# A change to a kernel

A Trainium2 kernel in raw Bass. Each change is traced through the code before it is run; then its result is given, and at the end why.

## The inputs

From the reference program:

~~~python
D_MODEL = 2048
BATCH = 1
SEQ = 256
DEPTH = 2
RET_HEAD_DIM = 256
RET_HEADS = (D_MODEL // 2) // RET_HEAD_DIM
RET_WIDTH = RET_HEADS * RET_HEAD_DIM
RET_CHUNK = 128
POOL_WINDOWS = (2, 4, 8, 16)
POOL_WIDTH = D_MODEL - RET_WIDTH
POOL_GROUP = POOL_WIDTH // len(POOL_WINDOWS)
EVEN_IN = 4 * RET_WIDTH + POOL_WIDTH
ATTN_HEAD_DIM = 64
ATTN_Q_HEADS = D_MODEL // ATTN_HEAD_DIM
ATTN_KV_HEADS = ATTN_Q_HEADS // 8
ATTN_GROUP = ATTN_Q_HEADS // ATTN_KV_HEADS
ATTN_Q_WIDTH = ATTN_Q_HEADS * ATTN_HEAD_DIM
ATTN_KV_WIDTH = ATTN_KV_HEADS * ATTN_HEAD_DIM
ODD_IN = ATTN_Q_WIDTH + 2 * ATTN_KV_WIDTH
WINDOW = 128
ATTN_BLOCK = 128
D_FF = 5632
CONV_WIDTH = 3
N_EVEN = (DEPTH + 1) // 2
N_ODD = DEPTH // 2
DEEPNORM_ALPHA = (2 * DEPTH) ** 0.25
DEEPNORM_BETA = (8 * DEPTH) ** -0.25
LN_EPS = 1e-5
kernel_name = 'hybrid_retention_pool_swa_sink_convffn'
_drawn_inputs = setup_inputs
def setup_inputs(seed: int = 0) -> dict:
    key = jax.random.key(seed)
    ks = jax.random.split(key, 16)
    def nrm(k, shape, scale):
        return jax.random.normal(k, shape, jnp.float32) * scale
    return {
        'x': nrm(ks[0], (BATCH, SEQ, D_MODEL), 1.0),
        'ln_gain': 1.0 + nrm(ks[1], (DEPTH, 2, D_MODEL), 0.02),
        'ln_bias': nrm(ks[2], (DEPTH, 2, D_MODEL), 0.02),
        'even_w_in': nrm(ks[3], (N_EVEN, D_MODEL, EVEN_IN), D_MODEL ** -0.5),
        'pool_w': nrm(ks[4], (N_EVEN, len(POOL_WINDOWS), POOL_GROUP, POOL_GROUP), POOL_GROUP ** -0.5),
        'pool_scale': 1.0 + nrm(ks[5], (N_EVEN, POOL_WIDTH), 0.1),
        'even_w_out': nrm(ks[6], (N_EVEN, D_MODEL, D_MODEL), DEEPNORM_BETA * D_MODEL ** -0.5),
        'attn_w_qkv': nrm(ks[7], (N_ODD, D_MODEL, ODD_IN), D_MODEL ** -0.5),
        'attn_b_qkv': nrm(ks[8], (N_ODD, ODD_IN), 0.02),
        'attn_sinks': nrm(ks[9], (N_ODD, ATTN_Q_HEADS), 0.5),
        'attn_w_out': nrm(ks[10], (N_ODD, ATTN_Q_WIDTH, D_MODEL), DEEPNORM_BETA * ATTN_Q_WIDTH ** -0.5),
        'ffn_w_in': nrm(ks[11], (DEPTH, D_MODEL, 2 * D_FF), D_MODEL ** -0.5),
        'ffn_conv_w': nrm(ks[12], (DEPTH, CONV_WIDTH, 2 * D_FF), CONV_WIDTH ** -0.5),
        'ffn_conv_b': nrm(ks[13], (DEPTH, 2 * D_FF), 0.02),
        'ffn_w_out': nrm(ks[14], (DEPTH, D_FF, D_MODEL), DEEPNORM_BETA * D_FF ** -0.5),
    }
def setup_inputs(seed=0):
    import zlib
    import numpy as np
    out = dict(_drawn_inputs(seed))
    spreads = {}
    factors = {'attn_b_qkv': 8.0, 'attn_sinks': 5.103, 'ffn_conv_b': 6.075}
    for name, (base, spread) in spreads.items():
        noise = np.random.default_rng([zlib.crc32(name.encode()), seed]).standard_normal(out[name].shape)
        drawn = base * np.exp(spread * noise) if base else spread * noise
        out[name] = jnp.asarray(drawn.astype(out[name].dtype))
    for name, factor in factors.items():
        out[name] = (out[name] * factor).astype(out[name].dtype)
    return out
~~~

## The kernel

This version passes the check below. Parts that the changes do not touch are left out, as marked.

~~~python
from contextlib import ExitStack
import numpy as np
import concourse.bass as bass
from concourse import mybir
F32 = mybir.dt.float32
F32R = mybir.dt.float32r
ALU = mybir.AluOpType
ACT = mybir.ActivationFunctionType
AX_X = mybir.AxisListType.X
P = 128
SEQ, D = 256, 2048
TOK = SEQ // P
KT = D // P
COLS = 512
GK = 4
KG = KT // GK
NCH = D // COLS
D_FF = 5632
FC = D_FF // COLS
FT = 2 * D_FF // P
TPC = COLS // P
CONV = 3
ALPHA = 4 ** 0.25
# ... lines 24 to 38 left out
HI_LEAD, LO_LEAD = 4, 3
# ... lines 40 to 49 left out
DUOS = FC // 2
PRODUCTS = 7
G_AT, V_AT, Q_AT, C_AT = [0] * FC, [0] * FC, [0] * DUOS, [0] * DUOS
# ... lines 53 to 57 left out
for chunk in (0, 1):
    place(G_AT, chunk, KG)
    place(V_AT, chunk, KG)
for duo in range(DUOS):
    place(G_AT, 2 * duo + 2, KG)
    place(V_AT, 2 * duo + 2, KG)
    place(Q_AT, duo, PRODUCTS)
    if 2 * duo + 3 < FC:
        place(G_AT, 2 * duo + 3, KG)
        place(V_AT, 2 * duo + 3, KG)
    place(C_AT, duo, KG)
# ... lines 69 to 78 left out
SUMS = {S_FFN[l] + Q_AT[p] + i: (i, 4 * (DUOS * l + p) + n)
        for l in range(2) for p in range(DUOS) for i, n in SUM_COUNTS.items()}
SLOT_OF = [s for s in range(S_END) if s not in SUMS or SUMS[s][0] == SUM_24]
LOAD_OF = {s: i for i, s in enumerate(SLOT_OF)}
FORMS = 8
X_11, X_21, D_3, X_12, X_22, D_1, D_2, D_4 = range(FORMS)
# ... lines 85 to 101 left out
TP_ODD = TP_FFN0 + 4 * FC
# ... lines 103 to 112 left out
def build_trunk(nc, x, ln_gain, ln_bias, even_w_in, pool_w, pool_scale, even_w_out, attn_w_qkv, attn_b_qkv,
# ... lines 114 to 122 left out
    with ExitStack() as ctx:
        sb = lambda name, shape, dt=F32: ctx.enter_context(nc.sbuf_tensor(name, shape, dt))
        sem = lambda name: ctx.enter_context(nc.semaphore(name))
# ... lines 126 to 133 left out
        gT = sb("gT", [P, TPC, 2 * SEQ], F32R)
        ident = sb("ident", [P, P])
        taps = sb("taps", [P, 8, FT])
# ... lines 137 to 146 left out
        with nc.sbuf_tensor("sum_lo", [P, 2, GK, COLS], F32R) as sum_lo:
            with nc.sbuf_tensor("front", [P, FRONT - 2 * D], F32):
                with nc.sbuf_tensor("forms", [P, FORMS - 2, TPC, 2, P], F32R) as forms:
# ... lines 150 to 170 left out
        prow, prow2 = rows[0:FT], rows2[0:18]
# ... lines 172 to 187 left out
        S = take(2, 2, 3 * P)
# ... lines 189 to 197 left out
        h = take(TPC, CONV - 1 + SEQ)
        conv_g = take(TPC, SEQ)
        gated = take(2, TPC, SEQ)
        diff = take(TPC, P)
# ... lines 202 to 227 left out
        added = sem("added")
# ... lines 229 to 239 left out
        proj_added = sem("proj_added")
        var_ready = sem("var_ready")
        std_ready = sem("std_ready")
        gain_ready = sem("gain_ready")
        gate_turned = sem("gate_turned")
# ... lines 245 to 250 stand in the diff
        g_ready = sem("g_ready")
        ffn_added = sem("ffn_added")
        summed = sem("summed")
        formed = sem("formed")
        form_hi = sem("form_hi")
        form_ready = sem("form_ready")
# ... lines 257 to 299 left out
        def form_at(f):
# ... lines 301 to 303 left out
            return flat.rearrange("p (t h n) -> p t h n", t=TPC, h=2)
        def form_value(f):
# ... lines 306 to 308 left out
            return gated[:, g, :, P * a:P * a + P]
        def ffn_counts(l):
            return S_FFN[l], TP_FFN[l], (2 * DUOS + NCH) * l
        @block.sync
        def _(sp):
# ... lines 314 to 329 left out
            def hidden(l, s, c, value):
                for kg in range(KG):
                    load(s + kg, w_ffn_in[l][:, GK * kg:GK * kg + GK, cols(c * COLS + value * D_FF)])
            def out_block(l, s, c, n):
                load(s, w_ffn_out[l][:, GK * c:GK * c + GK, cols(n * COLS)])
            def ffn(l):
                base = S_FFN[l]
                def chunk(c):
                    hidden(l, base + G_AT[c], c, 0)
                    hidden(l, base + V_AT[c], c, 1)
                chunk(0)
                chunk(1)
                for p in range(DUOS):
                    a, b = 2 * p, 2 * p + 1
                    chunk(a + 2)
                    q, s = base + Q_AT[p], base + C_AT[p]
# ... lines 346 to 349 left out
                    if b + 2 < FC:
# ... lines 351 to 353 left out
                for n in range(NCH):
                    if n == 2:
                        sp.wait_ge(used, base + Q_AT[DUOS - 1] + PRODUCTS)
                        load_params(2 * l + 1)
                    out_block(l, base + TAIL_AT + n, FC - 1, n)
# ... lines 359 to 380 left out
            for l in range(2):
                for k in range(CONV):
# ... lines 383 to 425 left out
        def _(pool):
# ... lines 427 to 431 left out
            for i, n in enumerate((2, 3)):
# ... lines 433 to 435 left out
                nc.gpsimd.tensor_tensor(xres[:, 0, c], xres[:, 0, c], lnp[:, 0, c], ALU.mult).then_inc(pool_step, 1)
                pool.wait_ge(pool_step, i + 1)
                nc.gpsimd.tensor_tensor(xres[:, 0, c], xres[:, 0, c], lnp[:, 1, c], ALU.add).then_inc(last_scaled, 1)
        @block.scalar
        def _(act):
# ... lines 441 to 469 left out
            def scale_gain(m):
                act.wait_ge(lnp_landed, 32 * (m + 1))
                nc.scalar.activation(lnp[:, 0], lnp[:, 0], ACT.Copy, scale=ALPHA).then_inc(gain_ready, 1)
# ... lines 473 to 491 left out
            def halves(n, bank, ended):
# ... lines 493 to 496 left out
                if n >= 2:
                    act.wait_ge(added, n - 1)
                nc.scalar.activation(half[:, n % 2], ps[:, bank:bank + 2, SEQ:2 * SEQ], ACT.Copy) \
                    .then_inc(half_out, 1)
            def ln_root(m, a):
                act.wait_ge(var_ready, 2 + TOK * m + a)
                nc.scalar.activation(rstd[:, a:a + 1], mean_var[:, a, 1:2], ACT.Sqrt, bias=ln_eps[:],
                                     scale=ALPHA ** 2).then_inc(std_ready, 1)
            for s, step in FIRST_STEPS:
                if step < GK:
                    high_piece(s, step)
                elif step >= 6:
# ... lines 509 to 512 left out
            for s in range(1, S_EVEN_OUT):
# ... lines 514 to 529 left out
                if s == PARAMS_AT + 1:
                    act.wait_ge(params_turned, 1)
                    for l in range(2):
                        nc.scalar.activation(taps[:, 4 * l:4 * l + 4],
                                             ps[:, 4 + l, 0:4 * FT].rearrange("p (t n) -> p t n", t=4), ACT.Copy) \
# ... lines 535 to 547 left out
                if 0 <= i < 2:
                    act.wait_ge(pool_mixed, i + 1)
                    for n in range(4 * i, 4 * i + 4):
                        nc.scalar.activation(poolT[:, n], ps[:, 4 + n // 2, SEQ * (n % 2):SEQ * (n % 2) + SEQ],
                                             ACT.Copy, scale=p_scale[:, n:n + 1]).then_inc(pool_out, 1)
# ... lines 553 to 564 left out
            def gelu(n, q):
                act.wait_ge(conv_done, n)
                nc.scalar.activation(conv_g[:, 2 * q:2 * q + 2], conv_g[:, 2 * q:2 * q + 2], ACT.Gelu) \
                    .then_inc(gelu_out, 1)
            def feed_forward(l):
                base, tp, _ = ffn_counts(l)
                gp = 2 * FC * l
                def kind_halves(c, value, bank, ended):
                    for q in range(2):
# ... lines 574 to 579 stand in the diff
                    elif f in (X_12, X_22):
                        act.wait_ge(gated_out, gp + 4 * p + 4)
                    else:
                        act.wait_ge(formed, 4 * (DUOS * l + p) + (D_3, D_1, D_2, D_4).index(f) + 1)
                    nc.scalar.activation(form_at(f)[:, :, 0], form_value(f), ACT.Copy).then_inc(form_hi, 1)
                def gated_high(q):
                    act.wait_ge(gated_out, gp + 2 * (FC - 1) + q + 1)
                    nc.scalar.activation(T[:, 2 * q:2 * q + 2, 0:SEQ], gated[:, 0, 2 * q:2 * q + 2], ACT.Copy) \
                        .then_inc(g_hi, 1)
                norm_fill(2 * l, base)
                for j in range(1, 8):
                    if j == 4:
                        act.wait_ge(used, base + 4)
                        act.wait_ge(added, tp)
                        for a in range(TOK):
                            nc.scalar.activation(tokens(tp + a), ps[:, a], ACT.Copy).then_inc(half_out, 1)
                    high(base + j + HI_LEAD)
                    if j == 5:
                        act.wait_ge(gate_turned, l + 1)
                        for q in range(2):
# ... lines 600 to 613 stand in the diff
                        chunk_gelu(1, j - 1)
                    if j == 2:
                        for f in (X_11, X_21, D_3):
                            form_high(0, f)
                for p in range(DUOS):
                    a, b, x = 2 * p + 2, 2 * p + 3, 4 * (p % 2)
                    y = 4 - x
# ... lines 621 to 626 stand in the diff
                                form_high(p, X_12)
                                form_high(p, X_22)
                            if j == 3:
                                for f in (D_1, D_2, D_4):
                                    form_high(p, f)
                    else:
                        for j in range(KG):
# ... lines 634 to 641 left out
                            if j == 1:
                                form_high(p, X_22)
                                form_high(p, D_1)
                            if j == 2:
                                form_high(p, D_2)
# ... lines 647 to 652 stand in the diff
                            chunk_gelu(a, j - 1)
                    kind_halves(a, 1, y, base + V_AT[a] + KG)
# ... lines 655 to 672 stand in the diff
                for j in range(KG + 2):
                    high(s + j + HI_LEAD)
                    if j in (1, 2):
                        gated_high(j - 1)
                    if j == 3:
                        scale_gain(2 * l + 1)
            feed_forward(0)
            def attention(s):
# ... lines 681 to 689 left out
                if 0 <= b < PAIRS:
                    act.wait_ge(att_max, b + 1)
                    for a in range(2):
                        for blk, (lo, n) in enumerate(((0, P), (P, 2 * P))):
                            nc.scalar.activation(S[:, b % 2, a, lo:lo + n], S[:, b % 2, a, lo:lo + n], ACT.Exp,
                                                 bias=nm[:, b, a, blk:blk + 1],
# ... lines 696 to 698 left out
            for s in range(S_ODD_IN + 1, S_FFN1 - 2):
                if s == S_ODD_IN + KG:
                    act.wait_ge(akv_ready, 1)
                    act.wait_ge(added, TP_ODD)
                    nc.scalar.activation(half[:, TP_ODD % 2], ps[:, 0:2, 0:SEQ], ACT.Copy).then_inc(half_out, 1)
                if s == S_ODD_IN + KG + 2:
                    act.wait_ge(added, TP_ODD + 1)
# ... lines 706 to 715 left out
            nc.scalar.activation(minus[:], ident[:], ACT.Copy, scale=-1.0).then_inc(act_step, 1)
            ln_root(3, 0)
            act.wait_ge(shift_ready, 1)
            for n in (2, 3):
                c = slice(COLS * n, COLS * n + COLS)
                nc.scalar.activation(xres[:, 0, c], xres[:, 0, c], ACT.Identity, bias=shift[:], scale=rstd[:, 0:1]) \
# ... lines 722 to 724 left out
            nc.scalar.activation(diag_mean[:], minus[:], ACT.Copy, scale=mean_var[:, 1, 0:1]).then_inc(mean_diag, 1)
            ln_root(3, 1)
            act.wait_ge(std_ready, 2 + TOK * 3 + 1)
            nc.scalar.activation(diag_std[:], ident[:], ACT.Copy, scale=rstd[:, 1:2]).then_inc(std_diag, 1)
            act.wait_ge(last_root, 1)
            act.wait_ge(last_mixed, 1)
            nc.scalar.activation(xres[:, 1, 0:COLS], ps[:, last_bank(0)], ACT.Copy, scale=last_rstd[:]) \
                .then_inc(last_quarter, 1)
        @block.vector
        def _(dve):
# ... lines 735 to 740 left out
            def low(s):
                if s >= S_END:
                    return
                dve.wait_ge(hi_ready, s + 1)
                vec.tensor_tensor(lo_at(s), raw_at(s), w_hi[:, s % RING].bitcast(F32),
                                  ALU.subtract).then_inc(lo_ready, 1)
# ... lines 747 to 765 left out
            def pair_sum(to, n, bank):
                dve.wait_ge(half_out, n + 1)
                vec.tensor_tensor(to, ps[:, bank:bank + 2, 0:SEQ], half[:, n % 2], ALU.add).then_inc(added, 1)
            def add_mixed(at, bank):
                return vec.scalar_tensor_tensor(at, ps[:, bank], 1.0 / ALPHA, at, ALU.mult, ALU.add)
            def add_chunk(n, bank, count_in, done=None):
                c = slice(COLS * n, COLS * n + COLS)
                add_mixed(xres[:, :, c], slice(bank, bank + 2)).then_inc(count_in, 1)
                if done is not None:
# ... lines 775 to 777 left out
            def add_half(a, n, bank, count_in=None):
                c = slice(COLS * n, COLS * n + COLS)
                ins = add_mixed(xres[:, a, c], bank)
                if count_in is None:
# ... lines 782 to 786 left out
            def center(a, c):
                return vec.scalar_tensor_tensor(xres[:, a, c], xres[:, a, c], mean_var[:, a, 0:1], lnp[:, 0, c],
                                                ALU.subtract, ALU.mult)
            def rescale(a, c):
                return vec.scalar_tensor_tensor(xres[:, a, c], xres[:, a, c], rstd[:, a:a + 1], lnp[:, 1, c],
                                                ALU.mult, ALU.add)
# ... lines 793 to 826 left out
            def second_half_norm(m, s):
# ... lines 828 to 832 left out
                low(s + 2)
# ... lines 834 to 837 left out
                low(s + 3)
                norm_low(m, 7)
            def projection_norm(m, bank, count_in, s):
                low(s + 1)
# ... lines 842 to 847 left out
            def pool_means(half_of):
                t0, edge = TPC * half_of, HALO + SEQ
                dve.wait_ge(added, 8 + 2 * half_of + 2)
                of, lag = uT[:, t0:t0 + TPC], 1
                for level in range(WINDOWS.index(WINDOWS[2 * half_of + 1]) + 1):
                    first = 2 if WINDOWS[2 * half_of] == lag else 0
                    to = sums[level % 2]
                    chain(vec.tensor_tensor(to[:, first:, 2 * lag - 1:edge], of[:, first:, 2 * lag - 1:edge],
                                            of[:, first:, lag - 1:edge - lag], ALU.add))
                    of, lag = to, 2 * lag
                for g in (2 * half_of, 2 * half_of + 1):
                    w, i = WINDOWS[g], 2 * (g % 2)
                    total = sums[g % 2][:, i:i + 2]
                    u, to = uT[:, 2 * g:2 * g + 2], pooledT[:, 2 * g:2 * g + 2]
                    vec.scalar_tensor_tensor(to[:, :, w - 1:], total[:, :, HALO + w - 1:], 1.0 / w, u[:, :, HALO + w - 1:],
                                             ALU.mult, ALU.subtract)
                    vec.memset(to[:, :, 0:1], 0.0)
                    if w > 2:
                        row = slice(HALO + 1, HALO + w - 1)
                        chain(vec.tensor_tensor(to[:, :, 1:w - 1], total[:, :, row],
                                                counts[:, g, 1:w - 1].unsqueeze(1).to_broadcast([P, 2, w - 2]),
                                                ALU.mult))
                        ins = vec.tensor_tensor(to[:, :, 1:w - 1], to[:, :, 1:w - 1], u[:, :, row], ALU.subtract)
# ... lines 871 to 873 left out
            for s, step in FIRST_STEPS:
                if step < GK:
                    low_piece(s, step)
                elif step >= 6:
# ... lines 878 to 880 left out
            low(KG)
            for s in range(1, S_EVEN_OUT):
                c, kg = divmod(s, KG)
                if kg == 0 and 1 <= c <= 4:
                    for q in range(2):
                        to = (qT, kT)[(c - 1) // 2]
                        t = TPC * ((c - 1) % 2) + 2 * q
                        pair_sum(to[:, t:t + 2], 2 * (c - 1) + q, 4 * ((c - 1) % 2) + 2 * q)
                if kg == 0 and c - 1 in U_CHUNKS:
                    for i, q in enumerate(U_HALVES[c - 1]):
                        t = TPC * (c - 7) + 2 * q
                        pair_sum(uT[:, t:t + 2, HALO:], 8 + 2 * (c - 7) + i, U_BANKS[c - 1][2 * q])
# ... lines 893 to 895 left out
                if 0 <= hd < RH:
# ... lines 897 to 899 left out
                    vec.tensor_tensor(probs[:, hd % 2], ps[:, ret_bank, 0:3 * P], dec[:, hd], ALU.mult) \
                        .then_inc(ret_probs, 1)
                if s > 1:
                    low(s + LO_LEAD)
                hd = s - (RET_AT + 2)
                if 0 <= hd < RH:
# ... lines 906 to 908 left out
                    if hd == RH - 1:
# ... lines 910 to 913 left out
                        vec.tensor_scalar(r_std[:], r_mv[:, :, 1:2], EPS, None, ALU.add).then_inc(var_ready, 1)
                if s == RET_AT + 7:
                    dve.wait_ge(std_ready, 1)
                    chain(vec.reciprocal(r_std[:], r_std[:]))
                    for hd in range(RH):
                        for a in range(TOK):
                            i = TOK * hd + a
                            yy = y_nat[:, a, RD * hd:RD * hd + RD]
                            ins = vec.tensor_scalar(yy, yy, r_mv[:, i, 0:1], r_std[:, i], ALU.subtract, ALU.mult)
                    chain(ins)
                if s == 4 * 9:
                    dve.wait_ge(vug_out, 3)
                    vec.tensor_tensor(y_nat[:, :, 0:COLS], y_nat[:, :, 0:COLS], silu_g[:, :, 0:COLS], ALU.mult) \
                        .then_inc(ret_gated, 1)
                    for blk in range(2):
                        vec.tensor_scalar(neg_sink[:, :, blk], sink_row[:], -1.0, None, ALU.mult)
# ... lines 930 to 937 left out
            vec.tensor_tensor(y_nat[:, :, COLS:RW], y_nat[:, :, COLS:RW], silu_g[:, :, COLS:RW], ALU.mult) \
# ... lines 939 to 941 left out
            for s in range(S_EVEN_OUT, S_FFN0 - 2):
# ... lines 943 to 945 left out
                    dve.wait_ge(used, s)
                    add_chunk(n, 2 * (n % 2), proj_added, n + 1)
                low(s + LO_LEAD)
            projection_norm(0, 2, (proj_added, NCH), S_FFN0)
            def feed_forward(l):
# ... lines 951 to 979 stand in the diff
                def gated_low(q):
                    dve.wait_ge(g_hi, 2 * l + q + 1)
                    vec.tensor_tensor(T[:, 2 * q:2 * q + 2, SEQ:2 * SEQ], gated[:, 0, 2 * q:2 * q + 2],
                                      T[:, 2 * q:2 * q + 2, 0:SEQ].bitcast(F32), ALU.subtract) \
                        .then_inc(g_ready, 1)
                def form_low(p, f):
                    dve.wait_ge(form_hi, FORMS * (DUOS * l + p) + f + 1)
                    vec.tensor_tensor(form_at(f)[:, :, 1], form_value(f), form_at(f)[:, :, 0].bitcast(F32),
                                      ALU.subtract).then_inc(form_ready, 1)
                def first_forms(p):
                    dve.wait_ge(gated_out, gp + 4 * p + 2)
# ... lines 991 to 993 left out
                def second_forms(p):
                    n = 4 * (DUOS * l + p)
                    dve.wait_ge(gated_out, gp + 4 * p + 4)
# ... lines 997 to 1000 left out
                    vec.scalar_tensor_tensor(form_value(D_2), form_value(D_1), -1.0, form_value(X_11),
                                             ALU.mult, ALU.subtract).then_inc(formed, 1)
                    form_low(p, X_22)
                    dve.wait_ge(formed, n + 3)
                    vec.scalar_tensor_tensor(form_value(D_4), form_value(X_12), -1.0, form_value(D_2),
                                             ALU.mult, ALU.subtract).then_inc(formed, 1)
# ... lines 1007 to 1009 left out
                def first_weight_sum(p):
# ... lines 1011 to 1013 left out
                    vec.tensor_tensor(raw_at(q + SUM_12), raw_at(q + W_11), raw_at(q + SUM_24), ALU.add) \
                        .then_inc(summed, 1)
                def weight_sums(p):
                    q, n = base + Q_AT[p], 4 * (DUOS * l + p)
                    dve.wait_ge(*landed(q + W_22))
                    vec.tensor_tensor(raw_at(q + SUM_24), raw_at(q + SUM_24), raw_at(q + W_22), ALU.add) \
                        .then_inc(summed, 1)
                    dve.wait_ge(summed, n + 1)
                    vec.tensor_tensor(raw_at(q + SUM_124), raw_at(q + SUM_12), raw_at(q + W_22), ALU.add) \
                        .then_inc(summed, 1)
                def last_weight_sum(p):
                    q, n = base + Q_AT[p], 4 * (DUOS * l + p)
                    dve.wait_ge(*landed(q + W_21))
                    dve.wait_ge(summed, n + 3)
                    vec.tensor_tensor(raw_at(q + SUM_ALL), raw_at(q + SUM_124), raw_at(q + W_21), ALU.add) \
                        .then_inc(summed, 1)
                def take_product(p, i, bank, a, n, sign, before=0):
                    r, c = READS * (DUOS * l + p), slice(COLS * n, COLS * n + COLS)
                    if before:
                        dve.wait_ge(quad_read, r + before)
                    vec.scalar_tensor_tensor(xres[:, a, c], ps[:, bank], sign / ALPHA, xres[:, a, c],
                                             ALU.mult, ALU.add).then_inc(quad_read, 1)
# ... lines 1036 to 1052 stand in the diff
                    a, b, x = 2 * p + 2, 2 * p + 3, 4 * (p % 2)
# ... lines 1054 to 1081 stand in the diff
                    take_product(p, 0, x, 1, 1, -1.0)
                    last_weight_sum(p)
                    low(s + 1 + LO_LEAD)
                    dve.wait_ge(used, s + 2)
                    take_product(p, 1, x + 1, 0, 0, 1.0)
                    low(s + 2 + LO_LEAD)
                    dve.wait_ge(used, s + 3)
                    take_product(p, 2, x + 3, 1, 1, -1.0, 1)
                    low(s + 3 + LO_LEAD)
                    dve.wait_ge(used, s + 4)
                    take_product(p, 3, x, 0, 1, -1.0)
                    low(s + 4 + LO_LEAD)
# ... lines 1094 to 1097 left out
                    dve.wait_ge(used, s + 6)
                    take_product(p, 7, x + 2, 0, 0, 1.0, 2)
                    dve.wait_ge(used, s + 7)
                    take_product(p, 8, x + 3, 1, 0, 1.0, 6)
                    low(s + 5 + LO_LEAD)
# ... lines 1103 to 1130 stand in the diff
                    if j == 2:
                        gated_low(1)
                        dve.wait_ge(used, s + 2)
                        add_chunk(2, 0, ffn_added)
                dve.wait_ge(used, tail)
                add_chunk(3, 2, ffn_added)
                low(tail + LO_LEAD)
                m, out0, s1 = 2 * l + 1, outs + 2 * DUOS, tail + NCH
                def last_piece_added(i):
# ... lines 1140 to 1144 left out
                    vec.scalar_tensor_tensor(xres[:, 1, c], ps[:, last_bank(3) + 1 - i, 0:256], 1.0 / ALPHA,
                                             xres[:, 1, c], ALU.mult, ALU.add).then_inc(ffn_added, 1)
                    dve.wait_ge(ffn_added, out0 + NCH + i)
                    return vec.bn_stats(stats[:, 1, NCH - 1 + i], xres[:, 1, c])
                def last_rescaled(q):
                    vec.scalar_tensor_tensor(xres[:, 1, columns(q)], xres[:, 1, columns(q)], last_rstd[:],
                                             lnp[:, 1, columns(q)], ALU.mult, ALU.add).then_inc(last_second, 1)
                low(s1)
                dve.wait_ge(used, s1 - ENDS)
                add_chunk(0, last_bank(0), ffn_added, out0 + 1)
                for n in range(1, NCH):
                    dve.wait_ge(last_half, HALVES_BY[m] - NCH + 1 + n)
                    ins = add_half(0, n, last_bank(n))
                    if n == 1 and l == 0:
                        low(s1 + 1)
                    if n == 1 and l == 1:
                        dve.wait_ge(gain_ready, m + 1)
                        vec.tensor_tensor(xres[:, 1, columns(0)], xres[:, 1, columns(0)], lnp[:, 0, columns(0)],
                                          ALU.mult).then_inc(last_gained, 1)
# ... lines 1164 to 1171 left out
                else:
                    inverse_root(m, 0, [columns(0), columns(1)])
                    vec.scalar_tensor_tensor(shift[:], mean_var[:, 0, 0:1], -1.0, rstd[:, 0:1],
                                             ALU.mult, ALU.mult).then_inc(shift_ready, 1)
# ... lines 1176 to 1192 left out
            def attention_max(s):
# ... lines 1194 to 1197 left out
                for a in range(2):
                    slope = 2.0 ** (-8.0 / AH * (2 * b + a + 1))
                    ins = vec.scalar_tensor_tensor(S[:, b % 2, a], dist, slope, ps[:, 4 + a, 0:3 * P],
                                                   ALU.mult, ALU.add)
# ... lines 1202 to 1205 left out
                chain(vec.scalar_tensor_tensor(nm[:, b], m_pair[:, b], -1.0, neg_sink[:, 2 * b:2 * b + 2],
                                               ALU.mult, ALU.min))
                vec.tensor_tensor(es[:, b], nm[:, b], neg_sink[:, 2 * b:2 * b + 2], ALU.subtract) \
                    .then_inc(att_max, 1)
            def attention_out(s):
                b = s - 1 - ATT_AT
                if 0 <= b - 1 < PAIRS:
                    p = b - 1
                    dve.wait_ge(att_exp, p + 1)
                    chain(vec.tensor_tensor(es[:, p], rs[:, p], es[:, p], ALU.add))
                    chain(vec.reciprocal(rinv[:, p], es[:, p]))
                    for blk, (lo, n) in enumerate(((0, P), (P, 2 * P))):
                        at = S[:, p % 2, :, lo:lo + n]
                        ins = vec.tensor_tensor(at, at, rinv[:, p, :, blk].unsqueeze(2).to_broadcast([P, 2, n]),
                                                ALU.mult)
# ... lines 1221 to 1233 left out
            for s in range(S_ODD_IN + 1, S_FFN1 - 2):
                cc = (s - S_ODD_IN) // KG - 2
                if s == S_ODD_IN + KG:
                    dve.wait_ge(used, s)
                    dve.wait_ge(const_landed, CONSTS + 32)
                    for a in range(TOK):
                        ins = vec.tensor_tensor(av[:, a], ps[:, a, SEQ:2 * SEQ], v_bias, ALU.add)
                    ins.then_inc(akv_ready, 1)
                if s == S_ODD_IN + KG + 1:
                    dve.wait_ge(key_turned, 1)
                    for t in range(2):
                        for hf in range(2):
                            r = slice(64 * hf, 64 * hf + 64)
                            ins = vec.tensor_scalar(akT[r, 2 * t + hf], ps[r, 2, SEQ * t:SEQ * t + SEQ],
                                                    qk_bias[r, 16 + t:17 + t], AD ** -0.5, ALU.add, ALU.mult)
                    ins.then_inc(added, 1)
                if (s - S_ODD_IN) % KG == 0 and 0 <= cc < 4:
                    for q in range(2):
                        n = TP_ODD + 1 + 2 * cc + q
                        dve.wait_ge(half_out, n + 1)
                        for i in range(2):
                            t = TPC * cc + 2 * q + i
                            ins = vec.scalar_tensor_tensor(aqT[:, t], ps[:, q_bank(cc) + 2 * q + i, 0:SEQ],
                                                           qk_bias[:, t:t + 1], half[:, n % 2, i],
                                                           ALU.add, ALU.add)
                        ins.then_inc(added, 1)
# ... lines 1260 to 1267 left out
                low(s + LO_LEAD)
# ... lines 1269 to 1271 left out
        def _(pe):
# ... lines 1273 to 1281 left out
            def turned_block(s, kg, banks, waits=()):
                def long_products():
                    for j in range(TPC):
# ... lines 1285 to 1292 left out
                def short_products():
                    for j in range(TPC):
# ... lines 1295 to 1303 left out
            def plain_tile(s, src, first_tile, bank, a, start, stop, c=slice(0, COLS), only=None):
                n = c.stop - c.start
                for k in range(GK) if only is None else (only,):
# ... lines 1307 to 1336 left out
            def first_step(s, k):
                t, last = GK * s + k, k == GK - 1
                pe.wait_ge(hi_ready, s + 1) if last else pe.wait_ge(first_hi, (GK - 1) * s + k + 1)
                for j in range(TPC):
# ... lines 1341 to 1345 left out
                for j in range(TPC):
# ... lines 1347 to 1393 left out
            def ends_second(blocks, m):
                for i, (s, src, tile, bank, start, stop) in enumerate(blocks):
                    for k in range(GK):
# ... lines 1397 to 1399 left out
                        if m is not None and GK * i + k in END_TURNS:
# ... lines 1401 to 1445 left out
            def turned_step(s, kg, k, tiles=TPC):
# ... lines 1447 to 1451 left out
            for s in range(KG, S_EVEN_OUT):
                c, kg = divmod(s, KG)
                if kg == 0:
                    if c == 1:
                        pe.wait_ge(t_ready, FILL_X + 8)
                    elif c <= 5:
                        pe.wait_ge(added, 2 * min(c - 1, 3))
                    elif c == 8:
                        pe.wait_ge(added, 10)
                    elif c == 9:
                        pe.wait_ge(added, 12)
                ready(s)
                if c < 4:
                    ins = turned_block(s, kg, range(4 * (c % 2), 4 * (c % 2) + TPC))
                elif c in U_CHUNKS:
                    waits = ((vug_out, 1), (vug_out, 2)) if c == 6 else ((added, 8), (added, 9))
# ... lines 1468 to 1472 left out
                if s == PARAMS_AT:
                    pe.wait_ge(const_landed, CONSTS)
                    pe.wait_ge(added, 8)
                    for i in range(8):
                        nc.tensor.transpose(ps[:, 4 + i // 4, FT * (i % 4):FT * (i % 4) + FT], prow[:, i],
                                            ident[0:FT, 0:FT])
# ... lines 1479 to 1505 left out
                if 0 <= i < 2:
                    pe.wait_ge(pooled_out, i + 1)
                    pe.wait_ge(ret_out, RH)
                    pe.wait_ge(added, 12)
# ... lines 1510 to 1568 left out
            def feed_forward(l):
                base, tp, outs = ffn_counts(l)
                token_halves(base, 2 * l)
                def turn_gate():
                    pe.wait_ge(half_out, tp + 2)
                    for j in range(TPC):
                        for a in range(TOK):
                            ins = nc.tensor.transpose(ps[:, 2 + j // 2, SEQ * (j % 2) + P * a:SEQ * (j % 2) + P * a + P],
                                                      tokens(tp + a)[:, P * j:P * j + P], ident[:])
                    ins.then_inc(gate_turned, 1)
                def hidden(at, bank, waits=(), gate=False):
                    s = base + at
                    for kg in range(KG):
# ... lines 1582 to 1584 left out
                        turned_block(s + kg, kg, range(bank, bank + TPC), waits if kg == 0 else ()).then_inc(used, 1)
                def evicted(c, value):
                    n = tp + 4 * c + 2 * value
                    return (added, n + 1), (added, n + 2)
                def quad(p, x):
                    s, r = base + Q_AT[p], READS * (DUOS * l + p)
                    pe.wait_ge(form_ready, FORMS * (DUOS * l + p + 1))
# ... lines 1592 to 1609 left out
                def pair_output(p, x, waits):
                    for i in range(KG):
                        s, bank = base + C_AT[p] + i, x + 2 * (i // 2)
# ... lines 1613 to 1641 left out
                pe.wait_ge(ffn_added, outs + 2 * DUOS)
# ... lines 1643 to 1681 left out
            def scores(b):
                if b < PAIRS:
                    pe.wait_ge(added, TP_ODD + 1 + 2 * (b // 4 + 1))
# ... lines 1685 to 1696 left out
            for s in range(S_ODD_IN + KG, S_ODD_OUT):
# ... lines 1698 to 1700 left out
                if kg == 0 and c == 1:
                    waits = ((added, TP_ODD + 1), (akv_ready, 1))
                elif kg == 0 and c >= 2:
                    waits = ((added, TP_ODD + 1 + 2 * (c - 1) + 1), (added, TP_ODD + 1 + 2 * (c - 1) + 2))
                turned_block(s, kg, range(q_bank(c), q_bank(c) + TPC), waits).then_inc(used, 1)
# ... lines 1706 to 1709 left out
            for i, (n, kg) in enumerate(ODD_OUT_ORDER[:-ENDS]):
                s = S_ODD_OUT + i
                b = s - ATT_AT
                if kg == 0 and n < 2:
                    pe.wait_ge(added, TP_ODD + 8 + n)
# ... lines 1715 to 1731 left out
def shape_tables():
# ... lines 1733 to 1741 left out
    taps = np.concatenate([mean, later], axis=2).transpose(1, 0, 2)
    i, j = np.arange(P)[:, None], np.arange(P)[None, :]
    own_block = np.where(j <= i, j - i, MASKED)
    before = np.where(j > i, j - i - P, MASKED)
# ... lines 1746 to 1764 left out
~~~

## The check

Each version is built for the chip and then run in the instruction-level simulator with its race detector on. The run must end, and the outputs must be finite and agree with the reference within bounds. A version can fail by a data race, a semaphore race, a deadlock, NaN or inf, wrong values, a read of memory that it has not written, or a refusal by the build. The simulator fills memory that was never written with NaN and refuses most reads of bytes that still belong to an earlier tile.

## Change 1, to the kernel above

~~~diff
--- before.py
+++ after.py
@@ -245,6 +245,7 @@
         key_turned = sem("key_turned")
         ln_chunk = sem("ln_chunk")
         conv_done = sem("conv_done")
+        tapped = sem("tapped")
         gelu_out = sem("gelu_out")
         gated_out = sem("gated_out")
         g_hi = sem("g_hi")
@@ -574,6 +575,20 @@
                         halves(tp + 4 * c + 2 * value + q, bank + 2 * q, ended)
                 def chunk_gelu(c, q):
                     gelu(gp + 2 * c + q + 1, q)
+                def first_taps(c, value):
+                    to = gated[:, c % 2] if value else conv_g
+                    for q in range(2):
+                        act.wait_ge(added, tp + 4 * c + 2 * value + q + 1)
+                        if value and c >= 2:
+                            act.wait_ge(form_ready, FORMS * (DUOS * l + (c - 2) // 2 + 1))
+                        elif c >= 1:
+                            act.wait_ge(gated_out, gp + 2 * (c - 1) + q + 1)
+                        for t in (2 * q, 2 * q + 1):
+                            at = (FT // 2) * value + TPC * c + t
+                            ins = nc.scalar.activation(to[:, t], h[:, t, 0:SEQ], ACT.Identity,
+                                                       bias=taps[:, 4 * l + 3, at:at + 1],
+                                                       scale=taps[:, 4 * l, at:at + 1])
+                        ins.then_inc(tapped, 1)
                 def form_high(p, f):
                     if f in (X_11, X_21):
                         act.wait_ge(gated_out, gp + 4 * p + 2)
@@ -600,14 +615,17 @@
                             nc.scalar.activation(h[:, 2 * q:2 * q + 2, CONV - 1:],
                                                  ps[:, 2 + q].rearrange("p (t n) -> p t n", t=2), ACT.Copy) \
                                 .then_inc(added, 1)
+                        first_taps(0, 0)
                     if j in (6, 7):
                         chunk_gelu(0, j - 6)
                 s = base + G_AT[1]
                 kind_halves(0, 1, 4, s)
+                first_taps(0, 1)
                 for j in range(KG):
                     high(s + j + HI_LEAD)
                 s = base + V_AT[1]
                 kind_halves(1, 0, 0, s)
+                first_taps(1, 0)
                 for j in range(KG):
                     high(s + j + HI_LEAD)
                     if j in (1, 2):
@@ -621,6 +639,7 @@
                     s = base + G_AT[a]
                     if p == 0:
                         kind_halves(1, 1, 4, s)
+                        first_taps(1, 1)
                         for j in range(KG):
                             high(s + j + HI_LEAD)
                             if j == 2:
@@ -647,6 +666,7 @@
                                 form_high(p, D_4)
                     s = base + V_AT[a]
                     kind_halves(a, 0, x, s)
+                    first_taps(a, 0)
                     for j in range(KG):
                         high(s + j + HI_LEAD)
                         if j in (1, 2):
@@ -655,18 +675,21 @@
                     s = base + Q_AT[p]
                     for j in range(PRODUCTS):
                         high(s + j + HI_LEAD)
+                    first_taps(a, 1)
                     if b < FC:
                         s = base + G_AT[b]
                         for j in range(KG):
                             high(s + j + HI_LEAD)
                         s = base + V_AT[b]
                         kind_halves(b, 0, x, s)
+                        first_taps(b, 0)
                         for j in range(KG):
                             high(s + j + HI_LEAD)
                             if j in (1, 2):
                                 chunk_gelu(b, j - 1)
                         s = base + C_AT[p]
                         kind_halves(b, 1, y, s)
+                        first_taps(b, 1)
                         for j in range(KG):
                             high(s + j + HI_LEAD)
                 s = base + C_AT[DUOS - 1]
@@ -951,29 +974,28 @@
                 base, tp, outs = ffn_counts(l)
                 gp = 2 * FC * l
                 chain(vec.memset(h[:, :, 0:CONV - 1], 0.0))
-                def convolve(c, value, q, conv, bank):
+                def kind_sums(c, value, bank):
+                    for q in range(2):
+                        pair_sum(h[:, 2 * q:2 * q + 2, CONV - 1:], tp + 4 * c + 2 * value + q, bank + 2 * q)
+                def convolve(c, value, q, conv):
                     t, n = 2 * q, tp + 4 * c + 2 * value + q
-                    if bank is not None:
-                        pair_sum(h[:, t:t + 2, CONV - 1:], n, bank + 2 * q)
                     dve.wait_ge(added, n + 1)
-                    for k in range(CONV):
+                    dve.wait_ge(tapped, 4 * (FC * l + c) + 2 * value + q + 1)
+                    for k in range(1, CONV):
                         for i in (t, t + 1):
                             at = (FT // 2) * value + TPC * c + i
                             tap = lambda row: taps[:, 4 * l + row, at:at + 1]
-                            if k == 0:
-                                ins = vec.tensor_scalar(conv[:, i], h[:, i, 0:SEQ], tap(0), tap(3), ALU.mult, ALU.add)
-                            else:
-                                ins = vec.scalar_tensor_tensor(conv[:, i], h[:, i, k:k + SEQ], tap(k), conv[:, i],
-                                                               ALU.mult, ALU.add)
+                            ins = vec.scalar_tensor_tensor(conv[:, i], h[:, i, k:k + SEQ], tap(k), conv[:, i],
+                                                           ALU.mult, ALU.add)
                         if k < CONV - 1 or value:
                             chain(ins)
                         else:
                             ins.then_inc(conv_done, 1)
-                def gate_pair(c, q, bank):
-                    convolve(c, 0, q, conv_g, bank)
-                def value_pair(c, q, bank):
+                def gate_pair(c, q):
+                    convolve(c, 0, q, conv_g)
+                def value_pair(c, q):
                     to = gated[:, c % 2]
-                    convolve(c, 1, q, to, bank)
+                    convolve(c, 1, q, to)
                     dve.wait_ge(gelu_out, gp + 2 * c + q + 1)
                     vec.tensor_tensor(to[:, 2 * q:2 * q + 2], to[:, 2 * q:2 * q + 2], conv_g[:, 2 * q:2 * q + 2],
                                       ALU.mult).then_inc(gated_out, 1)
@@ -1036,17 +1058,19 @@
                 for j in range(1, 8):
                     low(base + j + LO_LEAD)
                     if j in (5, 6):
-                        gate_pair(0, j - 5, None)
+                        gate_pair(0, j - 5)
                 s = base + G_AT[1]
+                kind_sums(0, 1, 4)
                 for j in range(KG):
+                    low(s + j + LO_LEAD)
                     if j < 2:
-                        value_pair(0, j, 4)
+                        value_pair(0, j)
+                s = base + V_AT[1]
+                kind_sums(1, 0, 0)
+                for j in range(KG):
                     low(s + j + LO_LEAD)
-                s = base + V_AT[1]
-                for j in range(KG):
                     if j < 2:
-                        gate_pair(1, j, 0)
-                    low(s + j + LO_LEAD)
+                        gate_pair(1, j)
                     if j == 2:
                         first_forms(0)
                 for p in range(DUOS):
@@ -1054,28 +1078,32 @@
                     y = 4 - x
                     s = base + G_AT[a]
                     for j in range(KG):
-                        if p == 0 and j < 2:
-                            value_pair(1, j, 4)
+                        if p == 0 and j == 0:
+                            kind_sums(1, 1, 4)
                         if p > 0 and j == 0:
                             dve.wait_ge(used, s)
                             add_chunk(3, 4 - x + 2, ffn_added)
                             first_forms(p)
                         low(s + j + LO_LEAD)
+                        if p == 0 and j < 2:
+                            value_pair(1, j)
                         if j == 1:
                             second_forms(p)
                         if j == 2:
                             last_forms(p)
                     s = base + V_AT[a]
+                    kind_sums(a, 0, x)
                     for j in range(KG):
-                        if j < 2:
-                            gate_pair(a, j, x)
                         if j == 1:
                             first_weight_sum(p)
+                            gate_pair(a, 1)
                             continue
                         if j == 2:
                             weight_sums(p)
                             low(s + 1 + LO_LEAD)
                         low(s + j + LO_LEAD)
+                        if j == 0:
+                            gate_pair(a, 0)
                     s = base + Q_AT[p]
                     low(s + LO_LEAD)
                     dve.wait_ge(used, s + 1)
@@ -1103,28 +1131,32 @@
                     low(s + 6 + LO_LEAD)
                     if b < FC:
                         s = base + G_AT[b]
+                        kind_sums(a, 1, y)
                         for j in range(KG):
+                            low(s + j + LO_LEAD)
                             if j < 2:
-                                value_pair(a, j, y)
+                                value_pair(a, j)
+                        s = base + V_AT[b]
+                        kind_sums(b, 0, x)
+                        for j in range(KG):
                             low(s + j + LO_LEAD)
-                        s = base + V_AT[b]
+                            if j < 2:
+                                gate_pair(b, j)
+                        s = base + C_AT[p]
+                        kind_sums(b, 1, y)
                         for j in range(KG):
-                            if j < 2:
-                                gate_pair(b, j, x)
-                            low(s + j + LO_LEAD)
-                        s = base + C_AT[p]
-                        for j in range(KG):
-                            if j < 2:
-                                value_pair(b, j, y)
                             if j == 2:
                                 dve.wait_ge(used, s + 2)
                                 add_chunk(2, x, ffn_added)
                             low(s + j + LO_LEAD)
+                            if j < 2:
+                                value_pair(b, j)
                 tail, c = base + TAIL_AT, FC - 1
                 s = base + C_AT[DUOS - 1]
+                kind_sums(c, 1, 4)
                 for j in range(KG):
                     if j < 2:
-                        value_pair(c, j, 4)
+                        value_pair(c, j)
                     low(s + j + LO_LEAD)
                     if j == 1:
                         gated_low(0)
~~~

### Trace

1. Hunks in order.
- `tapped` is a new semaphore.
- ACT gains `first_taps(c, value)`. It reads `h[:, t, 0:SEQ]` and `taps`, writes `conv_g` or `gated[:, c % 2]`, waits on `added`, `form_ready` or `gated_out`, and adds 2 to `tapped`.
- ACT calls are placed after the first eviction, after each `kind_halves` of chunks 0, 1 and b, after `kind_halves(a, 0, ...)`, and, for `(a, 1)`, after the seven product `high` calls.
- DVE gains `kind_sums`, both `pair_sum` calls in a row. `convolve` loses its `bank` and its k = 0 pass, and waits on `tapped`.
- DVE call sites put `kind_sums` at the phase start and put most `low` calls ahead of the pair work. In V_AT[a], `first_weight_sum` now precedes `gate_pair(a, 1)`.

2. Does the `tapped` count match? The ACT calls are (0,0), (0,1), (1,0), (1,1), then (a,0), (a,1), (b,0), (b,1) for p = 0..3, and (10,0), (10,1) for p = 4. That is 22 calls of 2, or 44 = 4·FC per layer. `convolve` waits for `4 * (FC * l + c) + 2 * value + q + 1`: 1 for (0,0,q0), 3 for (0,1,q0), 25 for (6,0,q0), 44 for (10,1,q1), and 45 at the start of layer 1. Only ACT increments, in call order. The increment sits on the second of two activations, and the ScalarE queue is strict FIFO, so it covers both tiles.

3. Can DVE overwrite `h` while ACT still reads it? `kind_sums(0, 1, 4)` writes h columns 2 on. Before it in DVE order, `gate_pair(0, 0)` and `gate_pair(0, 1)` waited for `tapped` 1 and 2. The same holds for `kind_sums(a, 1, y)` after both `gate_pair(a, ·)`, and for `kind_sums(b, 0, x)` after both `value_pair(a, ·)`. Every reuse of `h` follows waits for the two earlier `tapped` values.

4. Does ACT read finished sums? `first_taps` waits `added >= tp + 4c + 2 value + q + 1`. `pair_sum` number n makes `added` n + 1, with n = tp + 4c + 2 value + q. For (0,0), ACT itself increments `added` on the two PSUM copies and then waits for tp+1 and tp+2. DVE cannot supply those counts: its next `added` increment stands in `kind_sums(0, 1, 4)`, behind `gate_pair(0, 1)`, which waits for tp+2. So no foreign increment meets the wait.

5. `conv_g` reuse: `first_taps(c, 0)` for c ≥ 1 waits `gated_out >= gp + 2(c-1) + q + 1`, which is the product of chunk c-1 at q, the last reader of that part of `conv_g`. GELU then waits `conv_done`, which follows the k = 2 pass. The k = 1 pass comes after the `tapped` wait and is chained.

6. `gated` reuse: chunk 2's value writes `gated[:, 0]`, still read by duo 0's forms. The wait is `FORMS * (DUOS * l + 0 + 1)` = 8 in layer 0, all eight low forms. Chunk 3 gives (3-2)//2 = 0, also 8; chunk 4 gives 16; chunk 10 gives 40. In `second_forms`, D_2 reads X_11 and D_4 reads X_12 as their difference is made, and each difference precedes its own `form_low`. ACT's high forms precede their lows. Chunk 1's value writes `gated[:, 1]`, unused so far in this layer; chunk 0's writes `gated[:, 0]`, likewise. Each duo's readers end before its half is rewritten.

7. Does the start deadlock? ACT at j = 5 issues `high(base+9)`, the copies into `h`, and `first_taps(0, 0)`, with no DVE dependence beyond what stood before. DVE at j = 5 does `low(base+8)`, whose high half came at ACT j = 4, then `gate_pair(0, 0)`. ACT at j = 6 waits `conv_done` gp+1, which that pair supplies. DVE j = 6 needs hi base+9 and is met. Next, `kind_sums(0, 1, 4)` waits `half_out` tp+3 and tp+4. ACT issues both halves before `first_taps(0, 1)`; the second needs `added` tp+2, already there. DVE's two sums then release ACT. Both sides advance.

8. Middle trip, p = 0, V_AT[2]. ACT: `kind_halves(2, 0, 0, s)`, then `first_taps(2, 0)` waiting for `added` tp+9, tp+10 and `gated_out` gp+3, gp+4. DVE gave the latter in `value_pair(1, ·)` at G_AT[2], and runs `kind_sums(2, 0, 0)` before any `low` of this phase. DVE j = 0: `low(s+3)`, provided by ACT's last G_AT[2] `high(s+3)`. If a `high` needs `summed`, DVE reaches `first_weight_sum` at j = 1 with only `tapped` waits ahead, and ACT has already issued `first_taps(2, 0)`. `gate_pair(2, 1)` needs no GELU, so `weight_sums` is reached too. No cycle.

9. Products and after. ACT issues `kind_halves(a, 1, y, ...)`, highs to Q+10, then `first_taps(a, 1)`, which blocks on DVE's `kind_sums(a, 1, y)`. DVE must first finish `low(s + 6 + LO_LEAD)`, which is slot Q+9, and the products' `used` waits. Its highs are out already and the forms were made earlier. In G_AT[b], j = 0 needs hi Q+10, also out. j = 1 needs hi G+4, which ACT issues after `first_taps(a, 1)`, already released. For b, `first_taps(b, 0)` needs `value_pair(a, 1)` at j = 1, whose `low` is fed by ACT's j = 0 high. C_AT runs the same way.

10. Last trip: p = 4, a = 10, b = 11, x = 0, y = 4. ACT runs `first_taps(10, 1)` outside `if b < FC`. DVE runs `kind_sums(c, 1, 4)` with c = 10, bank 4 = y, before both `value_pair(c, ·)`. `gated_high` then waits gp+21 and gp+22. The pairing holds.

11. PSUM: the `pair_sum` calls read the same banks as before and no later in DVE order, still after `half_out`. PE's `evicted` waits keep their counts. `half[:, n % 2]` is refilled only after `added` n-1, the sum of n-2. No new PSUM operand appears.

12. Legality and parameters. Identity with `[P, 1]` bias and scale is within what ScalarE accepts and is already used for `xres`. The index reaches 44 + 40 + 3 = 87 < FT = 88; rows 4l and 4l+3 are tap 0 and the bias, matching the removed `tap(0)`, `tap(3)`. `taps` is written by ACT long before, with an increment whose name is left out. The ScalarE page says the affine is one rounding, so values change only at rounding level. The page also puts cheap functions in every table set.

13. Who orders the pad columns? `h[:, t, 0:SEQ]` includes columns 0 and 1, written only by DVE's `chain(vec.memset(h[:, :, 0:CONV - 1], 0.0))`; previously only DVE read them. ACT's own `added` counts prove nothing about the memset. Before the memset DVE has emitted lows up to base+3 (`low(s + 3)` in `second_half_norm` in layer 0). Slot base+4's low comes after it, and chaining puts the memset's completion before it. ACT waits `used` base+4 at j = 4, covering only slots to base+3, then `gate_turned` l+1 at j = 5. `turn_gate` is a helper of PE's `hidden` with `gate=True`, in omitted lines 1582 to 1584. If it stands after the first value block, PE has consumed low base+4 and the order is closed; the ring wait inside `high(base+9)` may close it too. Neither is printed. Every later call is closed by DVE's sums.

14. Reused storage: `conv_g` is now first written by ACT at j = 5. ACT has by then waited for PE through slot base+3, which lies behind the earlier attention or retention work and the norm pieces. No printed line contradicts this.

15. Weighing: counts, buffer reuse and both wait chains close at the first, middle and last trips. The riskiest new access is the read of `h`'s pad columns in `first_taps(0, 0)`, closed most plausibly by `gate_turned` behind a block that needed a post-memset low half. The riskiest new reuse, `h` under the sums, is closed by the `tapped` wait in `convolve`. The forecast is a pass, with a small chance of a data race at the pads.

Verdict before the run: it passes the check (chance of passing: 82 in 100).

### Result

The version passed the check. It also gave the right result on a Trainium2 chip.

## Why change 1 passed

A near version deadlocked:

~~~text
DeadlockException: Deadlock detected!
simulate(): machine quiescent with 8 timeline(s) still parked — deadlock:
  Core 0: DVE waits for ACT, ACT waits for DVE.
  Core 0: DVE is stuck at I-3788 (TensorTensor, kernel.py:768): hi_ready (Sem116) is 84 and must be >= 85. ACT I-1332 (Activation, kernel.py:451) would add 1, but comes 7 instructions after I-1323, where ACT is stuck; 301 more instructions would add to it.
  Core 0: ACT is stuck at I-1323 (EventSemaphore, just before kernel.py:588): added (Sem136) is 22 and must be >= 23. DVE I-3819 (TensorTensor, kernel.py:791) would add 1, but comes 18 instructions after I-3788, where DVE is stuck; 86 more instructions would add to it.
[cut]
~~~

From that version to this one:

~~~diff
--- before.py
+++ after.py
@@ -673,8 +673,8 @@
                             chunk_gelu(a, j - 1)
                     kind_halves(a, 1, y, base + V_AT[a] + KG)
-                    first_taps(a, 1)
                     s = base + Q_AT[p]
                     for j in range(PRODUCTS):
                         high(s + j + HI_LEAD)
+                    first_taps(a, 1)
                     if b < FC:
                         s = base + G_AT[b]
~~~

The tightest place is the order inside the product phase, where each engine feeds the other. DVE runs `low(s + 1 + LO_LEAD)` through `low(s + 6 + LO_LEAD)`, slots Q+4 to Q+9, before `kind_sums(a, 1, y)`. ACT's `first_taps(a, 1)` waits for those sums. In this version it stands after `for j in range(PRODUCTS): high(s + j + HI_LEAD)`, so highs to Q+10 are issued before ACT can block. That line order keeps it right.

The near version put `first_taps(a, 1)` ahead of that loop. ACT had then issued highs only to V+7, which is Q+3, giving `hi_ready` = Q+4. The message fits with Q = 80: `hi_ready` is 84, and DVE at I-3788 needs 85 for slot Q+4. ACT is stuck at I-1323 on `added` 23, which is tp + 4·2 + 2 + 0 + 1 with tp = 12: chunk 2, value, q = 0, layer 0. DVE's I-3819, which would add it, comes 18 instructions behind I-3788. ACT's I-1332, which would raise `hi_ready`, comes 7 behind I-1323.

The deciding rule comes from the code's waits, the in-order queues of ScalarE and VectorE (skill page), and the message.

The trace in hindsight. The forecast was right. Step 9 decided it: ACT issues highs to Q+10 and only then blocks, while DVE needs Q+9 before `kind_sums(a, 1, y)`. The near version's deadlock is exactly the loss of that order. 

Steps 13 and 14 rested on left-out lines: the place of `turn_gate` inside `hidden`, the waits in `high`, and the earlier use of the storage under `conv_g`. Step 8 left open whether a `high` needs `summed`. The simulator pass, with the race detector on, settles the pad columns and the storage reuse for the checker. The chip run showed a right result, which does not prove the order of the pad read.

To carry over. When work moved to another engine adds a wait there, list what that engine must still issue for the producer to reach the awaited increment, and check that all of it stands before the wait: here the product highs before `first_taps(a, 1)`.
